# A change to a kernel

A Trainium2 kernel in Tile. Each change is traced through the code before it is run; then its result is given, and at the end why.

## The inputs

From the reference program:

~~~python
D_MODEL = 1024
BATCH = 1
SEQ = 1024
DEPTH = 2
N_HEADS = D_MODEL // 128
QK_NOPE_DIM = 64
QK_ROPE_DIM = 32
QK_HEAD_DIM = QK_NOPE_DIM + QK_ROPE_DIM
V_HEAD_DIM = 64
ATTN_WIDTH = N_HEADS * V_HEAD_DIM
Q_LORA_RANK = D_MODEL // 4
KV_LORA_RANK = D_MODEL // 4
ROPE_THETA = 10000.0
Q_BLOCK = 128
FOURIER_WIDTH = D_MODEL // 2
FOURIER_GROUP_DIM = 128
N_FOURIER_GROUPS = FOURIER_WIDTH // FOURIER_GROUP_DIM
N_BRANCHES = 2
NORM_EPS = 1e-6
IN_WIDTH = (Q_LORA_RANK + KV_LORA_RANK + QK_ROPE_DIM + ATTN_WIDTH
            + 2 * FOURIER_WIDTH + N_BRANCHES * D_MODEL)
DEPTH_2 = 1
D_MIX = D_MODEL
ATT_HEADS = 8
ATT_HEAD_DIM = 64
ATT_WIDTH = ATT_HEADS * ATT_HEAD_DIM
KV_LATENT = 128
IDX_HEADS = 8
IDX_DIM = 32
TOPK_MAX = 256
SSM_WIDTH = D_MIX - ATT_WIDTH
GROUP_CH = 16
N_GROUPS = SSM_WIDTH // GROUP_CH
STATE = 64
DT_MIN = 0.001
DT_MAX = 0.1
LN_EPS = 1e-5
RMS_EPS = 1e-6
DEEPNORM_ALPHA = (2 * DEPTH_2) ** 0.25
DEEPNORM_BETA = (8 * DEPTH_2) ** -0.25
def setup_inputs(seed=0):
    out = dict(first_inputs(seed))
    for name, value in second_inputs(seed + 1).items():
        if name != "x":
            out[name + "_2"] = value
    return out
def setup_inputs(seed=0):
    import zlib
    import numpy as np
    out = dict(_drawn_inputs(seed))
    spreads = {}
    factors = {'norm_g': 4.479,
     'q_latent_g': 8.0,
     'kv_latent_g': 8.0,
     'w_uq': 3.597,
     'w_ukv': 3.25,
     'q_head_g': 8.0,
     'k_head_g': 8.0,
     'w_attn_proj': 3.245,
     'b_merge': 8.0,
     'kv_norm_g_2': 8.0,
     'w_uk_2': 3.288,
     'w_uv_2': 2.678,
     'log_dt_2': 64.0,
     'a_re_2': 64.0,
     'a_im_2': 64.0,
     'b_re_2': 64.0,
     'b_im_2': 64.0,
     'c_re_2': 64.0,
     'c_im_2': 64.0,
     'b_glu_2': 64.0,
     'ln_b_2': 5.699}
    for name, (base, spread) in spreads.items():
        noise = np.random.default_rng([zlib.crc32(name.encode()), seed]).standard_normal(out[name].shape)
        drawn = base * np.exp(spread * noise) if base else spread * noise
        out[name] = __import__('jax').numpy.asarray(drawn.astype(out[name].dtype))
    for name, factor in factors.items():
        out[name] = (out[name] * factor).astype(out[name].dtype)
    return out
~~~

## The kernel

This version passes the check below. Parts that the changes do not touch are left out, as marked.

~~~python
import math
from contextlib import ExitStack
import numpy as np
import concourse.bass as bass
import concourse.tile as tile
from concourse import mybir
from concourse._compat import with_exitstack
from concourse.masks import make_identity
F32 = mybir.dt.float32
F32R = mybir.dt.float32r
I32 = mybir.dt.int32
AF = mybir.ActivationFunctionType
OP = mybir.AluOpType
AX = mybir.AxisListType
S = 1024
D = 1024
NT = 8
# ... lines 18 to 25 stand in the diff
    return b.astype(np.uint32).view(np.float32)
C_HI, C_LO, C_CF, C_SF, C_COS, C_SIN, C_ALT, C_END = 0, 2048, 4096, 4224, 4352, 4608, 4864, 5120
def shape_tables():
# ... lines 29 to 31 left out
    for fn, odd in ((np.cos, 0), (np.cos, 1), (np.sin, 0), (np.sin, 1)):
        ph = (t[:, None] * (2 * r[None, :] + odd)) % 1024
        kinds.append(fn(2 * np.pi * ph / 1024).astype(np.float32))
# ... lines 35 to 48 left out
    alt = np.broadcast_to(np.where(np.arange(256) % 2 == 0, 1.0, -1.0).astype(np.float32), (128, 256))
    return np.ascontiguousarray(np.concatenate([hi, lo, cf, sf, cos2, sin2, alt], 1), np.float32)
class Weights:
# ... lines 52 to 57 left out
    def add(self, *subs):
        self.chunks.append(subs)
    def load(self, upto):
        k = self.k
        while self.loaded < min(upto, len(self.chunks)):
            n = self.loaded
            self.raw[n] = []
            for shape, dmas in self.chunks[n]:
                t = k.raw([128] + list(shape), F32, "wraw")
                for dst, src in dmas:
                    k.nc.sync.dma_start(dst(t), src)
                self.raw[n].append(t)
            self.loaded += 1
    def split(self, upto):
        k = self.k
        while self.cut < min(upto, len(self.chunks)):
# ... lines 74 to 76 left out
            for t in self.raw.pop(n):
                hi = k.s(list(t.shape), F32R, "whi")
                lo = k.s(list(t.shape), F32R, "wlo")
                k.nc.vector.tensor_copy(hi, t)
                k.nc.vector.tensor_tensor(lo, t, hi.bitcast(F32), op=OP.subtract)
                self.parts[n].append((hi, lo))
# ... lines 83 to 91 left out
class Kernel:
    def __init__(self, ctx, tc, a, out):
# ... lines 94 to 96 left out
        self.cp = e(tc.tile_pool(name="consts", bufs=1))
        self.wp = e(tc.tile_pool(name="work", bufs=1))
        self.pp = e(tc.tile_pool(name="psum", bufs=1, space=bass.MemoryType.PSUM))
        self.dp = e(tc.tile_pool(name="spill", bufs=1, space=bass.MemoryType.DRAM))
        self.n = 0
        self.W = Weights(self)
    def nm(self, name):
        self.n += 1
# ... lines 105 to 110 stand in the diff
        return self.wp.tile(shape, dt, tag="sm", bufs=24, name=self.nm(name))
    def c(self, shape, dt=F32, name="c"):
        return self.cp.tile(shape, dt, name=self.nm(name))
    def A(self, shape, dt=F32):
        return self.pp.tile(shape, dt, tag="A", bufs=2, name=self.nm("pA"))
    def B(self, shape, dt=F32):
        return self.pp.tile(shape, dt, tag="B", bufs=4, name=self.nm("pB"))
    def dram(self, shape, name):
        return self.dp.tile(shape, F32, name=self.nm(name))
    def rstd(self, ss, n, inv, eps):
# ... lines 121 to 123 left out
        nc.gpsimd.tensor_scalar(q, ss, inv, eps, op0=OP.mult, op1=OP.add)
        y = self.sm(sh)
        nc.vector.tensor_scalar(y.bitcast(I32), q.bitcast(I32), -0.5, float(0x5F3759DF), op0=OP.mult, op1=OP.add)
        for _ in range(3):
# ... lines 128 to 136 left out
    def split_ps(self, hi, lo, ps):
        self.nc.scalar.activation(hi, ps, AF.Copy)
        self.nc.vector.tensor_tensor(lo, ps, hi.bitcast(F32), op=OP.subtract)
    def mm3(self, ps, terms, first=True, last=True):
        mm = []
        for sh, sl, mh, ml in terms:
            mm += [(sh, mh), (sh, ml), (sl, mh)]
        for i, (st, mv) in enumerate(mm):
            self.nc.tensor.matmul(ps, st, mv, start=first and i == 0, stop=last and i == len(mm) - 1)
    def setup(self):
# ... lines 147 to 153 left out
        nc.scalar.dma_start(self.cf, tb[:, C_CF:C_COS])
        self.rope = self.c([128, 2, 8, 32])
# ... lines 156 to 162 stand in the diff
        for name, ap, n in (("b_merge", a["b_merge"].rearrange("l b (f p) -> (l b f) p", p=128), 32),):
            nc.scalar.dma_start(rows[at:at + n, :], ap)
            self.col[name] = at
            at += n
        for name, n in (("b_glu_2", 8), ("d_skip_2", 4)):
            ap = a[name].rearrange("l (f p) -> (l f) p", p=128) if name == "b_glu_2" else \
                a[name].rearrange("l (f g) c -> (l f) (g c)", f=4)
            nc.scalar.dma_start(rows[at:at + n, :], ap)
            self.col[name] = at
            at += n
        for name in ("q_head_g", "k_head_g"):
            nc.scalar.dma_start(rows[at:at + 2, 0:64], a[name][:, 0:64])
# ... lines 175 to 177 left out
        ps = self.B([128, 64])
        nc.tensor.transpose(ps, rows, self.ident[:64, :64])
# ... lines 180 to 189 stand in the diff
        nc.vector.memset(self.cap, 3e38)
        nc.gpsimd.affine_select(self.cap, self.cap, pattern=[[-1, 128]], compare_op=OP.is_ge, fill=-3e38, base=0, channel_multiplier=1)
        self.cmask = self.c([128, 256])
        nc.vector.memset(self.cmask, 0.0)
        nc.gpsimd.affine_select(self.cmask[:, 128:256], self.cmask[:, 128:256], pattern=[[-1, 128]], compare_op=OP.is_ge,
# ... lines 195 to 201 stand in the diff
    def column(self, name, i, n=128):
        j = self.col[name] + i
        return self.cols[:n, j:j + 1]
    def wsub(self, src, k0, nk, c0, nc_):
        ap = src.rearrange("(k p) n -> p k n", p=128)[:, k0:k0 + nk, c0:c0 + nc_]
        return ([nk, nc_], [(lambda t: t, ap)])
    def wsub2(self, src, k0, nk, c0, c1):
        v = src.rearrange("(k p) n -> p k n", p=128)
        return ([nk, 2, 128], [(lambda t, j=j: t[:, :, j, :], v[:, k0:k0 + nk, c:c + 128])
                               for j, c in enumerate((c0, c1))])
    def layer_weights(self, l):
# ... lines 213 to 225 left out
        for _ in range(2):
            for c in range(4):
                W.add(self.wsub(a["w_out"][l], 0, 4, 256 * c, 256), self.wsub(a["w_out"][l], 4, 4, 256 * c, 256))
    def act_tiles(self, name):
        return [[[None, None] for _ in range(2)] for _ in range(4)]
# ... lines 231 to 233 left out
    def hT_at(self, T, kt, tok0, n):
        half, o = divmod(tok0, 512)
        hi, lo = T[kt // 2][half]
        return hi[:, kt % 2, o:o + n], lo[:, kt % 2, o:o + n]
# ... lines 238 to 251 stand in the diff
        half = pair // 2
        if pair % 2 == 0:
            self.new_half(T, half, name)
        o = 256 * (pair % 2)
        for p in range(4):
            ps = self.B([128, 2, 256])
            for k in range(2):
                for j in range(2):
                    kt = 2 * p + k
                    nc.tensor.transpose(ps[:, k, 128 * j:128 * j + 128], hs[j][:, 128 * kt:128 * kt + 128], self.ident)
            hi, lo = T[p][half]
            self.split_ps(hi[:, :, o:o + 256], lo[:, :, o:o + 256], ps)
    def fm(self, T, parts, c0, half):
        ps = self.B([128, 512])
        terms = []
        kt = 0
        for hi, lo in parts:
            for k in range(hi.shape[1]):
                mh, ml = self.hT_at(T, kt, 512 * half, 512)
                terms.append((hi[:, k, c0:c0 + 128], lo[:, k, c0:c0 + 128], mh, ml))
                kt += 1
        self.mm3(ps, terms)
        return ps
    def tm(self, ps, T, parts, tok0, c0=None, n=None):
        terms = []
        kt = 0
        for hi, lo in parts:
            for k in range(hi.shape[1]):
                sh, sl = self.hT_at(T, kt, tok0, 128)
                terms.append((sh, sl, hi[:, k, :], lo[:, k, :]))
                kt += 1
        self.mm3(ps, terms)
    def stage_p1(self, l, T):
        nc = self.nc
        wq = self.W.get()
        self.W.ahead()
# ... lines 288 to 295 stand in the diff
            cn = []
            for j in range(4):
# ... lines 298 to 304 stand in the diff
        def trans(pair, cn):
            half, o = pair // 2, 256 * (pair % 2)
# ... lines 307 to 316 left out
        for half in range(2):
            ss = self.sm([128, 4, 2])
# ... lines 319 to 335 stand in the diff
            for p in pend:
                trans(*p)
            pend = post(half, cs, ss)
        self.p1_tail = lambda: [trans(*p) for p in pend]
    def rope_tables(self, l):
        nc, a = self.nc, self.a
        out = {}
        for name, f in (("q_head_g", DK ** -0.5), ("k_head_g", 1.0)):
            g = self.sm([128, 64])
# ... lines 345 to 351 stand in the diff
                                               op0=OP.mult, op1=OP.mult)
            out[name[0]] = t
        return out
    def stage_fourier(self, l, T):
        nc = self.nc
        tabs = []
        for base in (C_HI, C_LO):
            row = []
            for j in range(2):
# ... lines 361 to 363 left out
                row.append(t)
            tabs.append(row)
# ... lines 366 to 369 left out
        def dft(g, yh, yl, sp, zs):
            p1 = self.B([128, 512])
            p2 = self.B([128, 512])
            for ps, kinds in ((p1, (0, 1)), (p2, (2, 3))):
                for i, kind in enumerate(kinds):
# ... lines 375 to 384 stand in the diff
            nc.vector.tensor_tensor(f[:, 1:512:2], p1[:, 256:512], p2s[:, 256:512], op=OP.subtract)
            nc.vector.tensor_tensor(f[:, 1022:512:-2], p1e[:, 1:256], p2s[:, 1:256], op=OP.add)
            nc.vector.tensor_tensor(f[:, 1023:512:-2], p1[:, 256:512], p2s[:, 256:512], op=OP.add)
            nc.vector.tensor_copy(f[:, 512:513], sp[:, 1:2])
            G = self.s([128, 1024], F32, "G")
            nc.vector.tensor_tensor(G, f, zs, op=OP.mult)
            d = self.dram([128, 1024], "Gd")
            nc.sync.dma_start(d, G)
            self.Gd.append(d)
        for g in range(4):
            parts = [(h.rearrange("p k a b -> p k (a b)"), lo.rearrange("p k a b -> p k (a b)")) for h, lo in self.W.get()]
            u = self.s([128, 1024], F32, "u")
            for half in range(2):
                ps = self.fm(T, parts, 0, half)
                nc.scalar.activation(u[:, 512 * half:512 * half + 512], ps, AF.Copy)
# ... lines 400 to 404 left out
            nc.vector.tensor_tensor(upm[:, 1, 1:512], u[:, 1:512], rev, op=OP.subtract)
            fo = self.s([128, 4, 256], F32, "fold")
            pv, mv = upm[:, 0], upm[:, 1]
            nc.vector.tensor_tensor(fo[:, 0, 0:1], u[:, 0:1], u[:, 512:513], op=OP.add)
            nc.vector.tensor_tensor(fo[:, 1, 0:1], u[:, 0:1], u[:, 512:513], op=OP.subtract)
            nc.vector.memset(fo[:, 2:4, 0:1], 0.0)
            nc.vector.tensor_tensor(fo[:, 0, 1:256], pv[:, 1:256], pv[:, 511:256:-1], op=OP.add)
# ... lines 412 to 424 stand in the diff
                nc.scalar.activation(z, ps, AF.Sigmoid)
                nc.vector.tensor_tensor(z, ps, z, op=OP.mult)
# ... lines 427 to 431 left out
            for tt in range(2):
                for kind in range(4):
                    nc.tensor.matmul(py[:, tt, kind, :], fo[:, kind, 128 * tt:128 * tt + 128],
# ... lines 435 to 439 left out
            nc.scalar.activation(sp, px[:, 0:3], AF.Copy)
# ... lines 441 to 443 left out
            pend.append((g, yh, yl, sp, zs))
        self.fourier_tail = lambda: dft(*pend.pop())
    def stage_gates(self, l, T, extra=None):
        nc = self.nc
        self.Za, self.Gate = [], []
        for i in range(10):
            parts = self.W.get()
            for j in range(2):
# ... lines 452 to 467 left out
                nc.sync.dma_start(d, o)
                (self.Za if i < 2 else self.Gate).append(d)
# ... lines 470 to 477 stand in the diff
        nc.vector.tensor_tensor(tmp[:, :, 16:32], self.kpe[:, :, 0:16], sk[:, :, 16:32], op=OP.mult)
        nc.vector.tensor_tensor(kr, kr, tmp, op=OP.add)
# ... lines 480 to 483 left out
        def gemm_kv(t):
# ... lines 485 to 487 left out
            for n in range(2):
                self.mm3(ps[:, 512 * n:512 * n + 512],
# ... lines 490 to 501 stand in the diff
        def fin_kv():
            s2 = self.sm([128, 8, 8])
            nc.gpsimd.tensor_tensor(s2, ssv, self.ssk[:, :, None].to_broadcast([128, 8, 8]), op=OP.add)
            rr = self.rstd(s2, [8, 8], 1.0 / DK, 1e-6)
            for t in range(NT):
# ... lines 507 to 509 left out
                nc.gpsimd.tensor_tensor(k[:, :, 64:96], kr[:, t:t + 1, :].to_broadcast([128, 8, 32]),
                                        r.to_broadcast([128, 8, 32]), op=OP.mult)
        def gemm_q(t):
            hi, lo = self.cqT[t // 4]
            o = 128 * (t % 4)
            ps = self.A([128, 2, 512])
            for n in range(2):
# ... lines 517 to 524 stand in the diff
            nc.vector.tensor_reduce(ssq[t // 4][:, t % 4], sq, axis=AX.X, op=OP.add)
        def fin_q(half):
            rr = self.rstd(ssq[half], [4, 8], 1.0 / DK, 1e-6)
            for t in range(4 * half, 4 * half + 4):
                q = self.q[t]
                r = rr[:, t % 4, :, None]
# ... lines 531 to 537 stand in the diff
                p.tensor_tensor(q[:, :, 64:96], q[:, :, 64:96], cq, op=OP.mult)
                p.tensor_tensor(q[:, :, 64:96], q[:, :, 64:96], tm, op=OP.add)
        ssv = self.sm([128, 8, 8])
        ssq = [self.sm([128, 4, 8]) for _ in range(2)]
        for t in range(NT):
# ... lines 543 to 548 left out
    def stage_attention(self, l):
# ... lines 550 to 553 left out
        def head_t(h, what, half):
            src, g = (self.q, gq) if what == "q" else (self.k, gk)
# ... lines 556 to 559 left out
            for j in range(4):
                nc.tensor.transpose(ps[:96, 128 * j:128 * j + 128], src[4 * half + j][:, h, :], self.ident)
            sl = slice(512 * half, 512 * half + 512)
            nc.scalar.activation(hi[:, sl], ps[:96, :], AF.Copy, scale=g)
            nc.vector.scalar_tensor_tensor(lo[:, sl], ps[:96, :], g, hi[:, sl].bitcast(F32), op0=OP.mult, op1=OP.subtract)
# ... lines 565 to 575 stand in the diff
            qh, ql = qk[h, "q"]
            kh, kl = qk[h, "k"]
            ps = self.A([128, 1024])
            c = slice(128 * qt, 128 * qt + 128)
# ... lines 580 to 582 left out
            nm = self.sm([128, 1])
            nc.vector.tensor_reduce(nm, ps, axis=AX.X, op=OP.max, negate=True)
            p = self.s([128, 1024], F32, "p")
            nc.scalar.activation(p, ps, AF.Exp, bias=nm, accum_out=self.rs[h // 2][:, qt, h % 2:h % 2 + 1])
            st[h, qt] = p
        pt = {}
        def trans(h, qt):
            p = st.pop((h, qt))
            if qt % 2 == 0:
                pt[h, qt // 2] = [(self.s([128, 4, 256], F32R, "pth"), self.s([128, 4, 256], F32R, "ptl")) for _ in range(2)]
            o = 128 * (qt % 2)
            for j in range(2):
                ps = self.B([128, 4, 128])
                for i in range(4):
                    kt = 4 * j + i
                    nc.tensor.transpose(ps[:, i, :], p[:, 128 * kt:128 * kt + 128], self.ident)
                hi, lo = pt[h, qt // 2][j]
                self.split_ps(hi[:, :, o:o + 128], lo[:, :, o:o + 128], ps)
        def pv(h, qp):
            ps = self.B([128, 256])
            tiles = pt.pop((h, qp))
            for kt in range(8):
                hi, lo = tiles[kt // 4]
                v = vh[h // 2][kt // 4][:, kt % 4, h % 2, :]
                mm = [(ps, v, hi), (ps[0:64, :], v[:, 0:64], lo)]
# ... lines 608 to 614 stand in the diff
        def pair_end(hp):
            rec = self.sm([128, 8, 2])
            nc.vector.reciprocal(rec, self.rs[hp])
# ... lines 618 to 620 left out
            nc.sync.dma_start(za, self.Za[hp])
            return lambda: pair_fin(hp, wide, za)
        def pair_fin(hp, wide, za):
            o = self.o[hp]
# ... lines 625 to 632 left out
            if hp == 3:
                self.Oz.append(o)
# ... lines 635 to 637 left out
            self.Oz.append(d)
# ... lines 639 to 643 left out
        steps = [(h, qt) for h in range(8) for qt in range(8)]
        ends = []
        for i in range(len(steps) + 4):
            if i < len(steps):
                h, qt = steps[i]
                if qt == 0 and h % 2 == 0:
                    self.rs[h // 2] = self.sm([128, 8, 2])
                    self.o[h // 2] = self.s([128, 1024], F32, "o")
                score(h, qt)
            if 1 <= i <= len(steps):
                trans(*steps[i - 1])
            if i < len(steps):
                h, qt = steps[i]
                if h < 7 and 2 <= qt <= 5:
                    what, half = [("k", 0), ("k", 1), ("q", 0), ("q", 1)][qt - 2]
                    head_t(h + 1, what, half)
                if h % 2 == 1 and qt == 6 and h < 7:
                    pair_v(h // 2 + 1)
                if h == 7 and qt % 2 == 1:
                    self.G.append(self.load_split(self.Gd[qt // 2], "G"))
            if i >= 3 and i % 2 == 1 and (i - 3) < len(steps):
                h, qt = steps[i - 3]
                pv(h, qt // 2)
                if h % 2 == 1 and qt // 2 == 3:
                    ends.append((i + 2, pair_end(h // 2)))
# ... lines 669 to 674 left out
    def split_sb(self, r, name):
        hi = self.s([128, 1024], F32R, name + "h")
        lo = self.s([128, 1024], F32R, name + "l")
        self.nc.scalar.activation(hi, r, AF.Copy)
        self.nc.vector.tensor_tensor(lo, r, hi.bitcast(F32), op=OP.subtract)
# ... lines 680 to 710 left out
    def stage_out(self, l, M, nxt):
# ... lines 712 to 714 left out
        for half in range(2):
            xs = []
# ... lines 717 to 743 left out
        self.ng = self.s([128, 1024], F32, "ng")
        self.bcast(self.ng, self.a["norm_g"][l], 1024)
    def first(self):
        T = self.act_tiles("h")
        self.x_src = [self.a["x"][0][128 * t:128 * t + 128, :] for t in range(NT)]
        xs = []
# ... lines 750 to 760 left out
    def layer(self, l, T, last):
# ... lines 762 to 771 left out
        def nxt(pair, xs):
            hs = list(xs) if last else self.norm_a(l + 1, xs)
# ... lines 774 to 784 left out
        for _ in range(2):
# ... lines 786 to 811 left out
    def s5_params(self):
# ... lines 813 to 820 left out
        ps = self.B([128, 3, 16])
# ... lines 822 to 856 left out
        self.rho = self.c([128, 16])
# ... lines 858 to 860 left out
        v.tensor_tensor(self.rho, m4, m4, op=OP.mult)
# ... lines 862 to 899 left out
        for i, name in enumerate(("c_re_2", "c_im_2")):
            cr = self.raw([128, 2, 2, 64], F32, "s5c")
            src = a[name][0].rearrange("(h a b) c p -> h b a c p", h=2, b=2)
# ... lines 903 to 914 left out
    def s5_quarter(self, Q, eng):
# ... lines 916 to 919 left out
        tmp = self.s([128, 2, 4, 8, 16], F32, "s5t")
# ... lines 921 to 934 left out
        tv = tmp.rearrange("p a g s c -> p a g (s c)")
# ... lines 936 to 943 left out
        def pe():
            vt = self.s([128, 2, 4, 128], F32, "Vt")
            for i in range(2):
# ... lines 947 to 949 left out
                nc.scalar.activation(vt[:, i], ps, AF.Copy)
# ... lines 951 to 960 left out
            nc.scalar.activation(K[:, :, 7:15, :], ps, AF.Copy)
# ... lines 962 to 974 left out
    def stage_index(self, T):
        nc = self.nc
        wp = self.W.get()
# ... lines 978 to 980 left out
        craw = self.s([128, 8, 128], F32, "craw")
        ss = self.sm([128, 8])
# ... lines 983 to 985 left out
        def post(t, qs, ks):
# ... lines 987 to 989 left out
            if t >= 2:
                q = self.s([96, 8, 128], F32R, "qiT")
                nc.scalar.activation(q, ps.bitcast(F32), AF.Copy)
                self.qiT.append(q)
            kst.append(ks)
# ... lines 995 to 997 left out
                    nc.tensor.transpose(pk[:, j, :], kst[t - 3 + j], self.identr)
                nc.vector.tensor_copy(self.kiT[:, 128 * (t - 3):128 * t + 128], pk.rearrange("p a b -> p (a b)").bitcast(F32))
# ... lines 1000 to 1007 stand in the diff
                nc.scalar.activation(qs[:, :, o:o + 32], pq, AF.Copy, scale=sc)
            nc.vector.scalar_tensor_tensor(qs[:, :, 64:96], pq, sc, qs[:, :, 0:32].bitcast(F32), op0=OP.mult, op1=OP.subtract)
            ks = self.s([128, 96], F32R, "ks")
            for o in (0, 64):
                nc.scalar.activation(ks[:, o:o + 32], ps[:, 384:416], AF.Copy)
            nc.vector.tensor_tensor(ks[:, 32:64], ps[:, 384:416], ks[:, 0:32].bitcast(F32), op=OP.subtract)
            nc.scalar.activation(self.wi[:, t, :], ps[:, 416:424], AF.Copy, scale=8.0 ** -0.5)
            pend.append((t, qs, ks))
# ... lines 1016 to 1020 left out
        r = self.rstd(ss, 8, 1.0 / 128, 1e-6)
        cn = self.s([128, 8, 128], F32, "cn")
        for t in range(NT):
            nc.vector.scalar_tensor_tensor(cn[:, t, :], craw[:, t, :], r[:, t:t + 1], self.kvg, op0=OP.mult, op1=OP.mult)
        self.ctok = (self.s([128, 8, 128], F32R, "ch"), self.s([128, 8, 128], F32R, "cl"))
        nc.scalar.activation(self.ctok[0], cn, AF.Copy)
        nc.vector.tensor_tensor(self.ctok[1], cn, self.ctok[0].bitcast(F32), op=OP.subtract)
# ... lines 1028 to 1035 left out
    def chunks(w):
        out, o = [], 0
        while o < w:
            n = min(512, w - o)
            out.append((o, max(n, 256)))
            o += 512
        return out
    def stage_scores(self):
# ... lines 1044 to 1046 left out
        for j in range(2, NT):
            w = 128 * (j + 1)
            acc = self.s([128, w], F32, "score")
            for h in range(8):
# ... lines 1051 to 1056 left out
                if h == 0:
                    nc.vector.tensor_scalar(acc, r, wv, None, op0=OP.mult)
                else:
                    nc.vector.scalar_tensor_tensor(acc, r, wv, acc, op0=OP.mult, op1=OP.add)
            nc.vector.tensor_tensor(acc[:, w - 128:w], acc[:, w - 128:w], cap, op=OP.min)
            self.sc[j] = acc
    def topk(self):
        nc = self.nc
        v = nc.vector
        js = list(range(2, NT))
# ... lines 1067 to 1070 left out
        for i, j in enumerate(js):
            w = 128 * (j + 1)
            v.tensor_scalar(scr[:, :w], sc[j], 0.0, None, op0=OP.is_ge, op1=OP.add, accum_out=cnt[:, i:i + 1])
# ... lines 1074 to 1087 left out
        for bit in range(30, -1, -1):
            tr, c, take = self.sm([128, n], I32), self.sm([128, n]), self.sm([128, n], I32)
            v.tensor_scalar(tr, val, 1 << bit, None, op0=OP.bitwise_or)
            for i, j in enumerate(js):
                w = 128 * (j + 1)
                v.tensor_scalar(scr[:, :w], sc[j], tr.bitcast(F32)[:, i:i + 1], None, op0=OP.is_ge, op1=OP.add,
                                accum_out=c[:, i:i + 1])
# ... lines 1095 to 1118 left out
    def stage_proj2(self, T, tick):
        nc = self.nc
        self.Ud, self.Qd, self.Ad, self.Sd = [], [], [], []
        for i in range(8):
            parts = self.W.get()
            for j in range(2):
# ... lines 1125 to 1127 left out
                for half in range(2):
                    ps = self.fm(T, parts, 128 * j, half)
                    if kind == 0:
                        ov = o.rearrange("p (s k) -> p k s", s=8)[:, 64 * half:64 * half + 64, :]
                        nc.scalar.activation(ov, ps.rearrange("p (k s) -> p k s", s=8), AF.Copy)
                    elif kind == 1:
                        nc.scalar.activation(o[:, 512 * half:512 * half + 512], ps, AF.Copy)
# ... lines 1135 to 1143 left out
                (self.Ud, self.Qd, self.Ad, self.Sd)[kind].append(d)
    def stage_s5(self, tick):
# ... lines 1146 to 1148 left out
        def front(Q):
# ... lines 1150 to 1154 left out
            W = st["W"] = self.s([128, 8, 8, 16], F32, "Wl")
# ... lines 1156 to 1163 left out
        def vgemm(st):
# ... lines 1165 to 1172 left out
            nc.scalar.activation(v, ps.rearrange("p i g k -> p i (g k)"), AF.Copy)
            st["vv"] = v
        def scan(st, Q):
            v = st["vv"]
# ... lines 1177 to 1183 stand in the diff
            pool.tensor_tensor(a, v, ec[0], op=OP.mult)
            pool.tensor_tensor(b, v, ec[1], op=OP.mult)
            w = self.s([128, 2, 512], F32, "w5")
            pool.tensor_tensor(w[:, 0], a[:, 0], b[:, 1], op=OP.add)
            pool.tensor_tensor(w[:, 1], a[:, 1], b[:, 0], op=OP.subtract)
# ... lines 1189 to 1196 left out
            pool.tensor_tensor(X[:, 0, :, 1:128], av[:, 0, :, 0:127], bv[:, 1, :, 0:127], op=OP.subtract)
# ... lines 1198 to 1201 left out
        def out(st, Q):
# ... lines 1203 to 1213 left out
            nc.scalar.activation(y.rearrange("p (a b) k -> p b a k", b=2), ps, AF.Copy)
# ... lines 1215 to 1218 left out
            self.Yd.append(d)
# ... lines 1220 to 1231 left out
        for f in range(4):
# ... lines 1233 to 1237 left out
            ys.append(s)
            tick(2)
        for s in ys:
            nc.scalar.activation(s, s, AF.Gelu_apprx_tanh)
            hi, lo = self.s([128, 1024], F32R, "Yh"), self.s([128, 1024], F32R, "Yl")
            nc.scalar.activation(hi, s, AF.Copy)
            nc.vector.tensor_tensor(lo, s, hi.bitcast(F32), op=OP.subtract)
            Y.append((hi, lo))
            tick(1)
        self.Md = [None] * 8
        for i in range(4):
# ... lines 1249 to 1253 left out
            for half in range(2):
# ... lines 1255 to 1257 left out
                for b in (1, 0):
                    ps = self.B([128, 4, 128])
                    self.mm3(ps.rearrange("p s k -> p (s k)"),
# ... lines 1261 to 1267 stand in the diff
                    tick(1.5)
                nc.vector.scalar_tensor_tensor(ov[:, :, nat], pss[1], self.column("b_glu_2", i), g, op0=OP.add, op1=OP.mult)
# ... lines 1270 to 1273 left out
    def stage_dsa(self):
# ... lines 1275 to 1281 left out
        ps = self.B([128, 4, 128])
        for i in range(4):
            nc.tensor.transpose(ps[:, i, :], uk[:, 2 * i:2 * i + 2, :].rearrange("p h d -> p (h d)"), self.ident)
        for b in range(2):
            sl = slice(64 * b, 64 * b + 64)
            hv, lv = (w.rearrange("p (i b) c -> p i b c", b=2)[sl, :, b, :] for w in wz)
            nc.scalar.activation(hv, ps[sl], AF.Copy)
            nc.vector.tensor_tensor(lv, ps[sl], hv.bitcast(F32), op=OP.subtract)
# ... lines 1290 to 1292 left out
        nc.scalar.activation(wv[:, :, 0:64], uv, AF.Copy)
        nc.vector.tensor_tensor(wv[:, :, 64:128], uv, wv[:, :, 0:64].bitcast(F32), op=OP.subtract)
# ... lines 1295 to 1309 left out
        def score(h, j):
# ... lines 1311 to 1316 left out
            mx, nm = self.sm([128, 1]), self.sm([128, 1])
            p = self.s([128, w], F32, "p")
            mask = self.sc[j] if j >= 2 else self.cmask[:, 128 - 128 * j:256]
            nc.vector.tensor_tensor_reduce(p, ps[:, :w], mask, op0=OP.add, op1=OP.max, scale=1.0, scalar=-3e38, accum_out=mx)
            nc.gpsimd.tensor_scalar(nm, mx, -0.125, 0.0, op0=OP.mult, op1=OP.add)
            nc.scalar.activation(p, p, AF.Exp, bias=nm, scale=0.125, accum_out=rs[h // 2][:, j, h % 2:h % 2 + 1])
            st[h, j] = p
        def trans(h, j):
            p = st.pop((h, j))
            if j % 2 == 0:
# ... lines 1327 to 1329 left out
                i, kt = divmod(j + 1, 4)
                for t in pt[h, j // 2][i]:
                    nc.gpsimd.memset(t[:, kt, 0:128].bitcast(F32), 0.0)
            o = 128 * (j % 2)
            for i in range((j + 4) // 4):
                n = min(4, j + 1 - 4 * i)
                ps = self.B([128, n, 128])
                for k in range(n):
                    kt = 4 * i + k
                    nc.tensor.transpose(ps[:, k, :], p[:, 128 * kt:128 * kt + 128], self.ident)
                hi, lo = pt[h, j // 2][i]
                self.split_ps(hi[:, 0:n, o:o + 128], lo[:, 0:n, o:o + 128], ps)
        def pv(h, jp):
# ... lines 1343 to 1345 left out
            self.mm3(ps, [(ch[:, kt, :], cl[:, kt, :], tiles[kt // 4][0][:, kt % 4, :], tiles[kt // 4][1][:, kt % 4, :])
                          for kt in range(nk)])
# ... lines 1348 to 1351 left out
        def values(h):
            hi, lo = ol.pop(h)
            b = 64 * (h % 2)
            for half in range(2):
                sl = slice(512 * half, 512 * half + 512)
# ... lines 1357 to 1363 stand in the diff
            rec = self.sm([128, 8, 2])
            nc.vector.reciprocal(rec, rs[hp])
# ... lines 1366 to 1368 left out
            nc.sync.dma_start(ga, self.Ad[hp])
            def fin():
                o = o_[hp]
# ... lines 1372 to 1381 left out
                self.Md[hp] = d
# ... lines 1383 to 1386 left out
        for i in range(len(steps) + 5):
# ... lines 1388 to 1397 left out
            if i >= 3 and i % 2 == 1 and i - 3 < len(steps):
                h3, j3 = steps[i - 3]
                pv(h3, j3 // 2)
                if j3 // 2 == 3:
                    later.append((i + 1, lambda h=h3: values(h)))
                    if h3 % 2 == 1:
                        def end(hp=h3 // 2, at=i + 3):
                            later.append((at, pair_end(hp)))
                        later.append((i + 1, end))
# ... lines 1407 to 1410 left out
    def stage_final(self):
# ... lines 1412 to 1415 left out
        self.bcast(lg, self.a["ln_g_2"][0], 1024)
        self.bcast(lb, self.a["ln_b_2"][0], 1024)
        for half in range(2):
            xs = []
            sums = [self.sm([128, 4]) for _ in range(4)]
            for j in range(4):
                x = self.s([128, 1024], F32, "x")
                nc.sync.dma_start(x, self.x_src[4 * half + j])
                xs.append(x)
            for c in range(4):
                parts = self.W.get()
                for j in range(4):
# ... lines 1428 to 1430 left out
                    for k in range(8):
                        wh, wl = parts[k // 4]
                        terms.append((M[k][0][:, 128 * t:128 * t + 128], M[k][1][:, 128 * t:128 * t + 128],
                                      wh[:, k % 4, :], wl[:, k % 4, :]))
                    self.mm3(ps, terms)
                    xc = xs[j][:, 256 * c:256 * c + 256]
                    nc.vector.scalar_tensor_tensor(xc, xc, alpha, ps, op0=OP.mult, op1=OP.add, accum_out=sums[j][:, c:c + 1])
                    if j == 0:
                        self.W.ahead()
                    if c == 3:
                        x = xs[j]
                        mu, var = self.sm([128, 1]), self.sm([128, 1])
# ... lines 1443 to 1449 stand in the diff
                        nc.sync.dma_start(self.out[0][128 * t:128 * t + 128, :], x)
    def block2(self, T):
# ... lines 1452 to 1465 left out
        for _ in gen:
# ... lines 1467 to 1469 left out
    def run(self):
        for l in range(LAYERS):
            self.layer_weights(l)
        self.block2_weights()
        T = self.first()
        for l in range(LAYERS):
            T = self.layer(l, T, l == LAYERS - 1)
# ... lines 1477 to 1482 left out
_INS = ["x", "norm_g", "w_in", "q_latent_g", "kv_latent_g", "w_uq", "w_ukv", "q_head_g", "k_head_g", "w_attn_proj",
        "w_fourier_proj", "b_merge", "w_out", "w_in_2", "kv_norm_g_2", "w_uk_2", "w_uv_2", "log_dt_2", "a_re_2", "a_im_2",
        "b_re_2", "b_im_2", "c_re_2", "c_im_2", "d_skip_2", "w_glu_2", "b_glu_2", "w_out_2", "ln_g_2", "ln_b_2"]
def kernel(**inputs):
# ... lines 1487 to 1493 left out
    for name in _INS + ["tables"]:
        a = shape_tables() if name == "tables" else _np.ascontiguousarray(inputs[name])
        arrays[f"in_{name}_dram"] = a
        args[name] = nc.dram_tensor(f"in_{name}_dram", a.shape, _mybir.dt.from_np(a.dtype), kind="ExternalInput").ap()
# ... lines 1498 to 1502 left out
~~~

## The check

Each version is built for the chip and then run in the instruction-level simulator with its race detector on. The run must end, and the outputs must be finite and agree with the reference within bounds. A version can fail by a data race, a semaphore race, a deadlock, NaN or inf, wrong values, a read of memory that it has not written, or a refusal by the build. The simulator fills memory that was never written with NaN and refuses most reads of bytes that still belong to an earlier tile. Tile gives a tile its slot at its first write; tiles of one tag take their slots in the order in which the code first writes them, while other ready work may be reordered; a deadlock over slots is found when the kernel is built.

## Change 1, to the kernel above

~~~diff
--- before.py
+++ after.py
@@ -18,8 +18,9 @@
 H = 8
 DK = 96
 LAYERS = 2
-NSLOT = 40
+NSLOT = 39
 NRAW = 6
+NMID = 7
 def _round12(a):
     b = np.ascontiguousarray(a, np.float32).view(np.uint32).astype(np.uint64)
     b = ((b + 0x7FF + ((b >> 12) & 1)) >> 12) << 12
@@ -105,6 +106,8 @@
         return f"{name}_{self.n}"
     def s(self, shape, dt=F32, name="s"):
         return self.wp.tile(shape, dt, tag="s", bufs=NSLOT, name=self.nm(name))
+    def m(self, shape, dt=F32, name="m"):
+        return self.wp.tile(shape, dt, tag="m", bufs=NMID, name=self.nm(name))
     def raw(self, shape, dt=F32, name="raw"):
         return self.wp.tile(shape, dt, tag="raw", bufs=NRAW, name=self.nm(name))
     def sm(self, shape, dt=F32, name="sm"):
@@ -156,7 +159,7 @@
         nc.scalar.dma_start(self.rope, tb[:, C_COS:C_ALT].rearrange("p (a t d) -> p a t d", a=2, t=8))
         self.alt = self.c([128, 256])
         nc.scalar.dma_start(self.alt, tb[:, C_ALT:C_END])
-        rows = self.c([64, 128])
+        rows = self.s([64, 128], F32, "rows")
         nc.vector.memset(rows, 1.0)
         self.col = {}
         at = 0
@@ -180,10 +183,6 @@
         nc.scalar.activation(self.cols, ps, AF.Copy)
         i = self.col["q_head_g"]
         nc.vector.tensor_scalar(self.cols[:64, i:i + 2], self.cols[:64, i:i + 2], DK ** -0.5, None, op0=OP.mult)
-        self.latg = self.c([128, LAYERS, 512])
-        for l in range(LAYERS):
-            for j, name in enumerate(("q_latent_g", "kv_latent_g")):
-                self.bcast(self.latg[:, l, 256 * j:256 * j + 256], a[name][l], 256)
         self.kvg = self.c([128, 128])
         self.bcast(self.kvg, a["kv_norm_g_2"][0], 128)
         self.cap = self.c([128, 128])
@@ -195,7 +194,6 @@
                                 fill=-1e30, base=0, channel_multiplier=1)
         self.rank = self.c([128, 6])
         nc.gpsimd.iota(self.rank, pattern=[[128, 6]], base=2, channel_multiplier=1, allow_small_or_imprecise_dtypes=True)
-        self.junk = self.c([128, 1024], mybir.dt.bfloat16)
         self.hT = None
     def bcast(self, dst, vec, n):
         self.nc.scalar.dma_start(dst, bass.AP(tensor=vec.tensor, offset=vec.offset, ap=[[0, 128], [1, n]]))
@@ -238,14 +236,12 @@
     def norm_a(self, l, xs):
         nc = self.nc
         ss = self.sm([128, 2])
+        hs = [self.s([128, 1024], F32, "h") for _ in xs]
         for j, x in enumerate(xs):
-            nc.scalar.activation(self.junk, x, AF.Square, accum_out=ss[:, j:j + 1])
+            nc.scalar.activation(hs[j], x, AF.Square, accum_out=ss[:, j:j + 1])
         r = self.rstd(ss, 2, 1.0 / D, 1e-6)
-        hs = []
         for j, x in enumerate(xs):
-            h = self.s([128, 1024], F32, "h")
-            nc.vector.scalar_tensor_tensor(h, x, r[:, j:j + 1], self.ng, op0=OP.mult, op1=OP.mult)
-            hs.append(h)
+            nc.vector.scalar_tensor_tensor(hs[j], x, r[:, j:j + 1], self.ng, op0=OP.mult, op1=OP.mult)
         return hs
     def to_features(self, T, pair, hs, name):
         nc = self.nc
@@ -288,8 +284,11 @@
         wkv = self.W.get()
         self.cqT = [None, None]
         self.ckvT = [None, None]
-        self.kpe = self.s([128, 8, 32], F32, "kpe")
-        ssk = self.ssk = self.s([128, 8], F32, "ssk")
+        self.kpe = self.m([128, 8, 32], F32, "kpe")
+        latg = self.m([128, 512], F32, "latg")
+        for j, name in enumerate(("q_latent_g", "kv_latent_g")):
+            self.bcast(latg[:, 256 * j:256 * j + 256], self.a[name][l], 256)
+        ssk = self.ssk = self.sm([128, 8])
         pend = []
         def post(half, cs, ss):
             r = self.rstd(ss, [4, 2], 1.0 / 256, 1e-6)
@@ -298,7 +297,7 @@
                 c = cs[j]
                 for b in range(2):
                     sl = slice(256 * b, 256 * b + 256)
-                    nc.vector.scalar_tensor_tensor(c[:, sl], c[:, sl], r[:, j, b:b + 1], self.latg[:, l, sl],
+                    nc.vector.scalar_tensor_tensor(c[:, sl], c[:, sl], r[:, j, b:b + 1], latg[:, sl],
                                                    op0=OP.mult, op1=OP.mult)
                 cn.append(c)
             return [(2 * half, cn[0:2]), (2 * half + 1, cn[2:4])]
@@ -319,17 +318,19 @@
             cs = []
             for j in range(4):
                 t = 4 * half + j
-                c = self.s([128, 512], F32, "c")
+                if j % 2 == 0:
+                    cpair = self.s([128, 2, 512], F32, "c")
+                c = cpair[:, j % 2]
                 p1 = self.B([128, 256])
                 self.tm(p1, T, wq, 128 * t)
+                nc.scalar.activation(c[:, 0:256], p1, AF.Square, accum_out=ss[:, j, 0:1])
                 nc.scalar.activation(c[:, 0:256], p1, AF.Copy)
-                nc.scalar.activation(self.junk[:, :256], p1, AF.Square, accum_out=ss[:, j, 0:1])
                 p2 = self.B([128, 288])
                 self.tm(p2, T, wkv, 128 * t)
+                nc.scalar.activation(c[:, 256:512], p2[:, 0:256], AF.Square, accum_out=ss[:, j, 1:2])
                 nc.scalar.activation(c[:, 256:512], p2[:, 0:256], AF.Copy)
+                nc.scalar.activation(self.kpe[:, t, :], p2[:, 256:288], AF.Square, accum_out=ssk[:, t:t + 1])
                 nc.scalar.activation(self.kpe[:, t, :], p2[:, 256:288], AF.Copy)
-                nc.scalar.activation(self.junk[:, :256], p2[:, 0:256], AF.Square, accum_out=ss[:, j, 1:2])
-                nc.scalar.activation(self.junk[:, :32], p2[:, 256:288], AF.Square, accum_out=ssk[:, t:t + 1])
                 cs.append(c)
             if half == 0:
                 self.W.ahead()
@@ -345,7 +346,7 @@
             v = a[name][l]
             for o, lo, n in ((0, 64, 32), (32, 80, 16), (48, 64, 16)):
                 self.nc.scalar.dma_start(g[:, o:o + n], bass.AP(tensor=v.tensor, offset=v.offset + lo, ap=[[0, 128], [1, n]]))
-            t = self.s([128, 2, 8, 32], F32, "rope")
+            t = self.m([128, 2, 8, 32], F32, "rope")
             for j in range(2):
                 nc.vector.scalar_tensor_tensor(t[:, j], self.rope[:, j], f,
                                                g[:, None, 32 * j:32 * j + 32].to_broadcast([128, 8, 32]),
@@ -375,10 +376,10 @@
                     self.mm3(ps[:, 256 * i:256 * i + 256],
                              [(yh[:, tt, kind, :], yl[:, tt, kind, :], tab(0, kind, tt), tab(1, kind, tt))
                               for tt in range(2)])
-            p2s = self.s([128, 512], F32, "p2s")
+            p2s = self.m([128, 512], F32, "p2s")
             nc.scalar.activation(p2s[:, 0:256], p2[:, 0:256], AF.Copy)
             nc.vector.scalar_tensor_tensor(p2s[:, 256:512], self.alt, sp[:, 2:3], p2[:, 256:512], op0=OP.mult, op1=OP.add)
-            p1e = self.s([128, 256], F32, "p1e")
+            p1e = self.m([128, 256], F32, "p1e")
             nc.vector.scalar_tensor_tensor(p1e, self.alt, sp[:, 0:1], p1[:, 0:256], op0=OP.mult, op1=OP.add)
             f = self.s([128, 1024], F32, "f")
             nc.vector.tensor_tensor(f[:, 0:512:2], p1e, p2s[:, 0:256], op=OP.subtract)
@@ -412,13 +413,13 @@
             nc.vector.tensor_tensor(fo[:, 1, 1:256], pv[:, 1:256], pv[:, 511:256:-1], op=OP.subtract)
             nc.vector.tensor_tensor(fo[:, 2, 1:256], mv[:, 1:256], mv[:, 511:256:-1], op=OP.subtract)
             nc.vector.tensor_tensor(fo[:, 3, 1:256], mv[:, 1:256], mv[:, 511:256:-1], op=OP.add)
+            zs = self.s([128, 1024], F32, "zs")
             v = self.sm([128, 3])
             acc = self.sm([128, 1])
-            nc.vector.scalar_tensor_tensor(self.junk[:, :256], fo[:, 0, :], 1.0, self.alt, op0=OP.mult, op1=OP.mult, accum_out=acc)
+            nc.vector.scalar_tensor_tensor(zs[:, 0:256], fo[:, 0, :], 1.0, self.alt, op0=OP.mult, op1=OP.mult, accum_out=acc)
             nc.vector.tensor_copy(v[:, 0:1], pv[:, 256:257])
             nc.vector.tensor_tensor(v[:, 1:2], acc, pv[:, 256:257], op=OP.add)
             nc.vector.tensor_copy(v[:, 2:3], mv[:, 256:257])
-            zs = self.s([128, 1024], F32, "zs")
             for half in range(2):
                 ps = self.fm(T, parts, 128, half)
                 z = zs[:, 512 * half:512 * half + 512]
@@ -470,8 +471,8 @@
     def stage_qkv(self, l):
         nc = self.nc
         tabs = self.rope_tables(l)
-        kr = self.s([128, 8, 32], F32, "kr")
-        tmp = self.s([128, 8, 32], F32, "krt")
+        kr = self.m([128, 8, 32], F32, "kr")
+        tmp = self.m([128, 8, 32], F32, "krt")
         ck, sk = tabs["k"][:, 0], tabs["k"][:, 1]
         nc.vector.tensor_tensor(kr, self.kpe, ck, op=OP.mult)
         nc.vector.tensor_tensor(tmp[:, :, 0:16], self.kpe[:, :, 16:32], sk[:, :, 0:16], op=OP.mult)
@@ -490,12 +491,14 @@
                          [(hi[:, k, o:o + 128], lo[:, k, o:o + 128], wkv[k][0][:, 0, 512 * n:512 * n + 512],
                            wkv[k][1][:, 0, 512 * n:512 * n + 512]) for k in range(2)])
             pv = ps.rearrange("p (h d) -> p h d", h=8)
-            k = self.s([128, 8, 96], F32, "k")
+            kt, qt = self.s([128, 1024], F32, "k"), self.s([128, 1024], F32, "q")
+            k, q = (x[:, 0:768].rearrange("p (h d) -> p h d", h=8) for x in (kt, qt))
             self.k.append(k)
+            self.q.append(q)
+            self.v.append([x[:, 768:1024].rearrange("p (h d) -> p h d", h=4) for x in (kt, qt)])
             nc.scalar.activation(k[:, :, 0:64], pv[:, :, 0:64], AF.Copy)
-            if t % 2 == 0:
-                self.v.append(self.s([128, 2, 8, 64], F32, "v"))
-            nc.scalar.activation(self.v[t // 2][:, t % 2], pv[:, :, 64:128], AF.Copy)
+            for i in range(2):
+                nc.scalar.activation(self.v[t][i], pv[:, 4 * i:4 * i + 4, 64:128], AF.Copy)
             sq = self.s([128, 8, 64], F32, "sq")
             nc.scalar.activation(sq, k[:, :, 0:64], AF.Square)
             nc.vector.tensor_reduce(ssv[:, t], sq, axis=AX.X, op=OP.add)
@@ -517,8 +520,7 @@
                 self.mm3(ps[:, n, 0:384],
                          [(hi[:, k, o:o + 128], lo[:, k, o:o + 128], wq[k][0][:, 0, 384 * n:384 * n + 384],
                            wq[k][1][:, 0, 384 * n:384 * n + 384]) for k in range(2)])
-            q = self.s([128, 8, 96], F32, "q")
-            self.q.append(q)
+            q = self.q[t]
             nc.scalar.activation(q.rearrange("p (a h) d -> p a (h d)", a=2), ps[:, :, 0:384], AF.Copy)
             sq = self.s([128, 8, 96], F32, "sq")
             nc.scalar.activation(sq, q, AF.Square)
@@ -531,7 +533,7 @@
                 nc.vector.tensor_tensor(q, q, r.to_broadcast([128, 8, 96]), op=OP.mult)
                 cq = tabs["q"][:, 0, t:t + 1, :].to_broadcast([128, 8, 32])
                 sq_ = tabs["q"][:, 1, t:t + 1, :]
-                tm = self.s([128, 8, 32], F32, "qrt")
+                tm = self.m([128, 8, 32], F32, "qrt")
                 p = nc.gpsimd
                 p.tensor_tensor(tm[:, :, 0:16], q[:, :, 80:96], sq_[:, :, 0:16].to_broadcast([128, 8, 16]), op=OP.mult)
                 p.tensor_tensor(tm[:, :, 16:32], q[:, :, 64:80], sq_[:, :, 16:32].to_broadcast([128, 8, 16]), op=OP.mult)
@@ -565,11 +567,11 @@
         vh = {}
         def pair_v(hp):
             ts = [self.s([128, 4, 2, 128], F32R, "vh") for _ in range(2)]
-            for i in range(4):
-                src = self.v[i][:, :, 2 * hp:2 * hp + 2, :]
-                dst = ts[i // 2][:, 2 * (i % 2):2 * (i % 2) + 2]
-                nc.scalar.activation(dst[:, :, :, 0:64], src, AF.Copy)
-                nc.gpsimd.tensor_tensor(dst[:, :, :, 64:128], src, dst[:, :, :, 0:64].bitcast(F32), op=OP.subtract)
+            for t in range(NT):
+                src = self.v[t][hp // 2][:, 2 * (hp % 2):2 * (hp % 2) + 2, :]
+                dst = ts[t // 4][:, t % 4]
+                nc.scalar.activation(dst[:, :, 0:64], src, AF.Copy)
+                nc.gpsimd.tensor_tensor(dst[:, :, 64:128], src, dst[:, :, 0:64].bitcast(F32), op=OP.subtract)
             vh[hp] = ts
         st = {}
         def score(h, qt):
@@ -608,7 +610,7 @@
                 for j, (o, w, m) in enumerate(mm if kt < 7 else mm[::-1]):
                     nc.tensor.matmul(o, w, m[:, kt % 4, :], start=kt == 0 and j == 0, stop=kt == 7 and j == 1,
                                      skip_group_check=True)
-            tmp = self.s([64, 256], F32, "ot")
+            tmp = self.m([64, 256], F32, "ot")
             nc.scalar.activation(tmp, ps[64:128, :], AF.Copy)
             b = 64 * (h % 2)
             nc.vector.tensor_tensor(self.o[h // 2][b:b + 64, 256 * qp:256 * qp + 256], ps[0:64, :], tmp, op=OP.add)
@@ -1000,8 +1002,8 @@
         for t in range(NT):
             ps = self.B([128, 424])
             self.tm(ps, T, wp, 128 * t)
+            nc.scalar.activation(craw[:, t, :], ps[:, 0:128], AF.Square, accum_out=ss[:, t:t + 1])
             nc.scalar.activation(craw[:, t, :], ps[:, 0:128], AF.Copy)
-            nc.scalar.activation(self.junk[:, :128], ps[:, 0:128], AF.Square, accum_out=ss[:, t:t + 1])
             qs = self.s([128, 8, 96], F32R, "qs")
             pq = ps[:, 128:384].rearrange("p (h d) -> p h d", h=8)
             for o in (0, 32):
@@ -1177,7 +1179,7 @@
             e = st["e"].rearrange("p (i n) -> p i n", i=2)
             ec = [e[:, i:i + 1, :].to_broadcast([128, 2, 512]) for i in range(2)]
             a, b = self.s([128, 2, 512], F32, "ra"), self.s([128, 2, 512], F32, "rb")
-            rho = self.s([128, 4, 128], F32, "rho")
+            rho = self.m([128, 4, 128], F32, "rho")
             pool.tensor_copy(rho, self.rho[:, 4 * Q:4 * Q + 4, None].to_broadcast([128, 4, 128]))
             pool.memset(rho[:, :, 0:1], 0.0)
             rf = rho.rearrange("p g k -> p (g k)")
@@ -1261,7 +1263,7 @@
                              [(wh[:, k, b, :], wl[:, k, b, :], Y[k][0][:, sl], Y[k][1][:, sl]) for k in range(4)])
                     pss.append(ps.rearrange("p s k -> p k s"))
                     if b == 1:
-                        g = self.s([128, 128, 4], F32, "sg")
+                        g = self.m([128, 128, 4], F32, "sg")
                         nc.scalar.activation(g, pss[0], AF.Sigmoid, bias=self.column("b_glu_2", 4 + i))
                     if half == 0 and b == 1:
                         self.W.ahead()
@@ -1357,7 +1359,7 @@
                 ps = self.B([128, 512])
                 nc.tensor.matmul(ps, wv[:, h, :], hi[:, sl], start=True, stop=False, skip_group_check=True)
                 nc.tensor.matmul(ps[0:64, :], wv[:, h, 0:64], lo[:, sl], start=False, stop=True, skip_group_check=True)
-                tmp = self.s([64, 512], F32, "ot")
+                tmp = self.m([64, 512], F32, "ot")
                 nc.scalar.activation(tmp, ps[64:128, :], AF.Copy)
                 nc.vector.tensor_tensor(o_[h // 2][b:b + 64, sl], ps[0:64, :], tmp, op=OP.add)
         def pair_end(hp):
@@ -1443,7 +1445,7 @@
                         nc.vector.tensor_reduce(mu, sums[j], axis=AX.X, op=OP.add)
                         nc.vector.tensor_scalar(mu, mu, 1.0 / D, None, op0=OP.mult)
                         nc.vector.tensor_scalar(x, x, mu, None, op0=OP.subtract)
-                        nc.scalar.activation(self.junk, x, AF.Square, accum_out=var)
+                        nc.scalar.activation(self.s([128, 1024], F32, "sqj"), x, AF.Square, accum_out=var)
                         r = self.rstd(var, 1, 1.0 / D, 1e-5)
                         nc.vector.scalar_tensor_tensor(x, x, r, lg, op0=OP.mult, op1=OP.mult)
                         nc.vector.tensor_tensor(x, x, lb, op=OP.add)
~~~

### Trace

1. Hunks in order.
 - `NSLOT` 40→39 and `NMID = 7`; a new tag "m" in the work pool.
 - `rows` moves from constants to tag "s".
 - `latg` (4096 B) and `junk` (2048 B) leave the constants.
 - `norm_a` creates its `h` tiles early and uses them as Square output.
 - Stage p1: `kpe` and a per-layer `latg` go to "m", `ssk` goes to "sm", and `c` becomes half of a pair tile. Square now precedes Copy into the same bytes.
 - `rope`, `p2s`, `p1e`, `kr`, `krt`, `qrt`, `ot`, `rho` and `sg` go to "m".
 - `zs` is created earlier and takes the alternating-sum scratch.
 - `gemm_kv` packs k+v and q+v into two 4 KiB tiles; `pair_v` loops over eight tokens tiles.
 - `craw` takes its Square, and the final stage uses a new `sqj` tile.

2. Space per partition. Tag "s" is 39·4096 = 159744. Tag "m" has its largest tiles at 512 words (`rope` 2·8·32, `rho` 4·128, `sg` 128·4, `p2s` 512, `ot` 512), so 7·2048 = 14336. "raw" at [4,256] is 6·4096 = 24576. "sm" has a largest printed shape of 64 words, so 24·256 = 6144. Together 204800.
 Visible constants: `cf` 1024, `rope` 2048, `alt` 1024, `cols` 256, `kvg` 512, `cap` 512, `cmask` 1024, `rank` 24 (32 padded), `rho` 64, and identities of 512 each if `identr` is a separate constant. This is 7520, giving 212320 against about 208 KiB.
 The slack is about 500 bytes. The net change is +14336 −4096 −4096 −2048 −512 = +3584. The old total by the same count is 208736. Some constants may stand in left-out lines, so the space question stays open as a small risk; nothing printed exceeds the limit.

3. `rows`: `memset(rows, 1.0)` covers all 64×128 before the DMAs overwrite parts, then `transpose(ps, rows, ...)` reads. The tile is 512 B in a 4 KiB slot and its last printed reader is the transpose. Its contents are complete.

4. `norm_a`: for pair tiles j=0,1, ACT writes `hs[j]` with Square and `ss[:, j]`, then DVE writes `hs[j]` whole from `x`, `r` and `self.ng`. Can DVE's write pass ACT's? The tile dependency is a write after write across engines, and `r` also depends on `ss`. Two `h` tiles are held as before, in the same first-write order. The squares never reach `to_features`, since the second write covers all 1024 columns.

5. Stage p1, `latg`. Two `bcast` DMAs fill columns 0:256 and 256:512, and `post` reads `latg[:, sl]` for b=0,1, so both halves are written. For layer 1 the new tile is reloaded from `self.a[name][l]`, and the vector is 256 wide. Each layer gets its own gain.

6. Pair tiles. Half 0: j=0 creates `cpair`, j=1 uses its second half, j=2 creates another, j=3 uses that one's second half. `c = cpair[:, j % 2]` is [128,512]. Does a later `cpair` rebind corrupt `cs`? No, `cs` holds views. `post` pairs `cn[0:2]` and `cn[2:4]`, which match the tiles. Four slots shrink to two of 4096 B.
 For j=0, Square writes c[:,0:256] and the sum, then Copy overwrites the same bytes. Both are on ACT, a FIFO engine, and the dependency is tracked. The last write is the Copy, so values are right. `p2` columns 256:288 go the same way to `kpe[:, t]`. For t=7 the index is still inside eight.

7. `ssk` in "sm": eight columns written for t=0..7, then read in `fin_kv` through `[:, :, None]`. It holds one of 24 slots through Fourier and gates. Does a long-lived tile block later ones? Slots come from a free pool, so it costs only one. Concurrent small tiles printed there (`ss`, `v`, `acc`, `sp`, `ssv`, two `ssq`, rstd temporaries) stay below 24.

8. Tag "m" peaks. Fourier: `kpe`, perhaps `latg`, `p2s`, `p1e` = 4. Stage qkv: `kpe`, two `rope`, `kr`, `krt` = 5, leaving two for `qrt`. `kpe` and `krt` retire once `kr` is final, so fin_q for t=0, 4 and 7 always finds slots. Attention uses `ot` alone, retired by the following DVE add. In block 2, `rho`, `sg` and `ot` are each short; `sg` lives across one more GEMM. None of these waits on a later "m" tile. No cycle appears.

9. `zs`: DVE writes columns 0:256 with `accum_out=acc`, then Sigmoid overwrites 0:512 and 512:1024, followed by the multiply. `acc` reads fo·alt, as before. `zs` is requested before the `upm` reads finish. Is that tile needed to free it? The `upm` copies to `v` do not depend on `zs` by data, apart from the one adding `acc`, and about four slots (`kpe`, `ssk`, `p2s`, `p1e`) left this tag around here. The pressure falls.

10. Packed q/k/v. `kt` is 1024 words: 0:768 as [8,96], 768:1024 as [4,64] = 256 words, exact. `self.v[t][i]` takes `pv[:, 4i:4i+4, 64:128]`, so heads 0–3 sit in the k tile and 4–7 in the q tile.
 For t=0 the k tile is first written by the K copy and the q tile by the i=1 V copy, both before `sq`. `gemm_q` later fills `self.q[t]`; `q.rearrange("p (a h) d -> p a (h d)")` merges stride 96 with 96 elements, legal. The bytes are disjoint from V.
 The loop at 543–548 is left out; `gemm_q(t)` needs `gemm_kv(t)` traced first, otherwise a Python index error. The old order cannot be read, but the name order and `ckvT` setup suggest kv first.
 Slots: 8+8+4 = 20 before, 16 now, though q slots are taken earlier.

11. `pair_v`: hp=0 reads heads 0:2 of v[t][0]; hp=1 heads 2:4 of it; hp=2 heads 0:2 of v[t][1]; hp=3 heads 2:4, which are global 6 and 7. The destination `ts[t // 4][:, t % 4]` is [128,2,128], and `pv` reads `[kt // 4][:, kt % 4, h % 2, :]`. It matches. The GpSimd operands are all SBUF.

12. `craw`: Square then Copy for 128 columns, final value raw. `sqj` is written only, 1024 fp32, and retires at once. In the final stage M holds 16, gains 2, `x` 4 to 8, and weights 4 to 8, so about 35 of 39.

13. One slot fewer elsewhere. Index, scores and `stage_out` lose nothing from "s" except the shrink. Their live sets depend on left-out lines (`stage_out`, block 2 order), so a slot deadlock there cannot be excluded from the print.

14. Weighing: values and ordering hold at every printed place. The residual risks are a slot deadlock at 39 in a tight unseen stage, then a space refusal with about 500 bytes unaccounted. The riskiest new access is the V part in the q tile, closed by `self.v.append([x[:, 768:1024]...])` lying outside the 0:768 view. The forecast is a pass.

Verdict before the run: it passes the check (chance of passing: 73 in 100).

### Result

The version passed the check.

## Why change 1 passed

A near version deadlocked:

~~~text
DeadlockException: Deadlock detected!
Tile c_164_756 (needed by I-782, InstActivation from kernel.py::324) is waiting for a slot of tag 'm' of pool 'work' (bufs=7); all of that tag's slots are held by c_133_429, c_136_486, c_139_543, c_142_600, c_161_699, kpe_129_423, latg_130_424.
Tile pB_171_871 (needed by I-872, InstMatmult from kernel.py::148) is waiting for a slot of tag 'B' of pool 'psum' (bufs=4); all of that tag's slots are held by pB_165_757, pB_166_784, pB_168_814, pB_169_841.
If the tiles on a line above must be live at the same time, raise bufs= for their tag or give some of them another tag.
  line 1499, in kernel: with _tile.TileContext(nc) as tc:
~~~

From that version to this one:

~~~diff
--- before.py
+++ after.py
@@ -319,5 +319,7 @@
             for j in range(4):
                 t = 4 * half + j
-                c = self.m([128, 512], F32, "c")
+                if j % 2 == 0:
+                    cpair = self.s([128, 2, 512], F32, "c")
+                c = cpair[:, j % 2]
                 p1 = self.B([128, 256])
                 self.tm(p1, T, wq, 128 * t)
~~~

The place nearest to breaking is slot pressure in `stage_p1`. The loop keeps normalised token tiles in `pend` for `trans` while the next half fills new ones. In this version `if j % 2 == 0:` creates `cpair = self.s([128, 2, 512], F32, "c")` and `c = cpair[:, j % 2]`, so eight token tiles need four slots of tag "s", which has 39. Tag "m", with `NMID = 7`, then holds only `kpe` and `latg` there.

The near version took `c = self.m([128, 512], F32, "c")`. Its message lists all seven "m" slots as held: `kpe_129_423`, `latg_130_424`, and five `c` tiles. `c_164_756`, the sixth of the c tiles named, has no slot for its first write, an `InstActivation`. The four "B" banks are held too, and `pB_171_871` waits for one. Likely the evacuation of `p1` cannot run without its `c`, so its bank stays held and the transposes that would free older `c` tiles get none; the message does not name that chain.

The deciding rule comes from the message and the builder's stated behaviour: a tile needs a free slot of its tag at its first write. A deadlock found while building leaves no program, so no chip is reached.

The trace in hindsight. The forecast was right. Steps 6 and 8 cover the deciding place: step 6 moves the `c` tiles to four 4096 B slots of "s", and step 8 counts "m" peaks, but it never counts stage p1, where only `kpe` and `latg` stay.

Step 3 says "The tile is 512 B in a 4 KiB slot", which holds: 128·4 = 512.

Step 9 holds: "about four slots (`kpe`, `ssk`, `p2s`, `p1e`) left this tag" while `NSLOT` fell by one, so "The pressure falls" where those four were held together.

Step 13 holds: no hunk moves an "s" tile in the index stage, the scores or `stage_out`, and the step itself says that their live sets depend on left-out lines.

Steps 2, 10, 12 and 13 rest partly on left-out lines. The pass settles space, the gemm order and slots at 39.

To carry over. When tiles move to a tag with few slots, count those still held for delayed work, together with the PSUM slots their evacuation and transposes need, at each stage that uses the tag.
